# A change to a kernel

A Trainium2 kernel in raw Bass. Each change is traced through the code before it is run; then its result is given, and at the end why.

## The inputs

From the reference program:

~~~python
D_MODEL = 1024
BATCH = 1
SEQ = 512
DEPTH = 2
N_MIXERS = 2
N_RG_LAYERS = (DEPTH + 1) // 2
N_NSA_LAYERS = DEPTH // 2
RMS_EPS = 1e-6
D_FF = 4 * D_MODEL
D_RNN = D_MODEL
RG_BLOCKS = 4
RG_BLOCK_W = D_RNN // RG_BLOCKS
CONV_W = 4
RG_C = 8.0
N_HEADS = 16
HEAD_DIM = D_MODEL // N_HEADS
N_KV_GROUPS = 4
HEADS_PER_GROUP = N_HEADS // N_KV_GROUPS
CMP_LEN = 32
CMP_STRIDE = 16
CMP_RATIO = CMP_LEN // CMP_STRIDE
SLC_LEN = 64
N_SELECT = 16
WINDOW = 512
Q_BLOCK = 128
Q_COLS = N_HEADS * HEAD_DIM
KV_COLS = N_KV_GROUPS * HEAD_DIM
GATE_COLS = 3 * N_HEADS
NSA_IN_COLS = Q_COLS + 6 * KV_COLS + GATE_COLS
ALIBI_MAX = 8.0
NEG_INF = -1e30
FORCE_BONUS = 1e4
CHUNK = 64
D_FF_2 = 2816
NORM_EPS = 1e-6
A_HEADS = 4
A_QK_DIM = 64
A_V_DIM = 2 * A_QK_DIM
A_WIDTH = A_HEADS * A_V_DIM
A_COLS = 3 * A_WIDTH
B_HEAD_DIM = 64
B_WIDTH = D_MODEL - A_WIDTH
B_HEADS = B_WIDTH // B_HEAD_DIM
B_DECAY_RANK = 64
B_A_RANK = 64
B_GATE_RANK = 128
B_VRES_RANK = 32
B_LN_EPS = 64e-5
C_HEADS = 4
def setup_inputs(seed=0):
    out = dict(first_inputs(seed))
    for name, value in second_inputs(seed + 1).items():
        if name != "x":
            out[name + "_2"] = value
    return out
def setup_inputs(seed=0):
    import zlib
    import numpy as np
    out = dict(_drawn_inputs(seed))
    spreads = {}
    factors = {'rg_b_a': 34.253,
     'rg_b_x': 8.0,
     'nsa_b_gate': 8.0,
     'nsa_pe_k': 64.0,
     'nsa_pe_v': 5.154,
     'rwkv_w_up_2': 6.517}
    for name, (base, spread) in spreads.items():
        noise = np.random.default_rng([zlib.crc32(name.encode()), seed]).standard_normal(out[name].shape)
        drawn = base * np.exp(spread * noise) if base else spread * noise
        out[name] = __import__('jax').numpy.asarray(drawn.astype(out[name].dtype))
    for name, factor in factors.items():
        out[name] = (out[name] * factor).astype(out[name].dtype)
    return out
~~~

## The kernel

This version passes the check below. Parts that the changes do not touch are left out, as marked.

~~~python
from contextlib import ExitStack
import math
import concourse.bass as bass
from concourse import mybir
F32 = mybir.dt.float32
F32R = mybir.dt.float32r
ACT = mybir.ActivationFunctionType
ALU = mybir.AluOpType
AX = mybir.AxisListType
P = 128
S = 512
D = 1024
# ... lines 13 to 25 left out
def build(nc, a, out):
    ctx = ExitStack()
    with ctx:
# ... lines 29 to 43 left out
        tmp = sb("tmp", [P, 8, S])
# ... lines 45 to 52 left out
        pbank = [ctx.enter_context(nc.psum_tensor(f"bank{i}", [P, S], F32)) for i in range(8)]
        t_zone = nc.sbuf_base - AR * 4
        HC = S // 2
        th = nc.alloc_sbuf_tensor_at("th", [P, 4, 7, 2, HC], F32R, offset=t_zone)
        th_raw = nc.alloc_sbuf_tensor_at("th_raw", [P, 4, 7, 2, HC], F32, offset=t_zone)
        snap = arena[:, 4 * 7 * S:4 * 7 * S + S].rearrange("p (c n) -> p c n", c=2)
# ... lines 59 to 62 left out
        def tiles(at, n, w=S):
# ... lines 64 to 67 left out
        tiles_out = sem("tiles_out")
# ... lines 69 to 75 left out
        gate_done = sem("gate_done")
        prod_done = sem("prod_done")
        uhi_done = sem("uhi_done")
        ulo_done = sem("ulo_done")
        added = sem("added")
        silu_done = sem("silu_done")
# ... lines 82 to 99 left out
        LEFT, RIGHT = slice(0, S // 2), slice(S // 2, S)
# ... lines 101 to 103 left out
        seven_act, seven_dve = sem("seven_act"), sem("seven_dve")
# ... lines 105 to 108 left out
        def at(c, i, k):
            return c if i is None else i * k + c
# ... lines 111 to 142 left out
        FFN = {}
        def mlp(i):
            up = a["mlp_w_up"][i].rearrange("(k p) (c n) -> c p k n", p=P, n=256)
            down = a["mlp_w_down"][i].rearrange("(c k p) n -> c p k n", k=2, p=P)
            return dict(gu=1, groups=NG1, w=[up], down=down, swiglu=False, dst=x)
        def swi(l, i):
# ... lines 149 to 152 left out
            return dict(gu=2, groups=NG2, w=[g, u], down=down, swiglu=True, dst=fsum)
        SEVEN = {"f0": 4, "f1": 4, "s00": 3, "s01": 3, "s10": 3, "s11": 3}
        def seven(name, g):
            return name in SEVEN and SEVEN[name] <= g < FFN[name]["groups"]
# ... lines 157 to 160 left out
        PLAN = [("setup",), ("norm", None, 0, PG["mix"]), ("rg",), ("norm", None, 0, PG["ffn"]), ("ffn", "f0")]
        FFN["f0"] = mlp(0)
# ... lines 163 to 176 left out
        for step in PLAN:
# ... lines 178 to 226 left out
        before = [0]
        landed = []
        for n, (parts, outs) in enumerate(stream):
            before.append(before[-1] + outs)
            landed.append((landed[n - 2] if n > 1 else 0) + 16 * (1 if parts is None else len(parts)))
        TOTAL = len(stream)
        ffn_base, k = {}, 0
        for step in PLAN:
            if step[0] == "ffn":
                ffn_base[step[1]] = k
                k += FFN[step[1]]["groups"]
        norm_no = {i: sum(s_[0] == "norm" for s_ in PLAN[:i]) for i in range(len(PLAN))}
        owed_no = {i: sum(s_[0] in ("norm", "post") and s_[1] is not None for s_ in PLAN[:i]) for i in range(len(PLAN))}
        seven_base, act7_base, dve7_base, scaled_base, t_no = {}, {}, {}, {}, {}
        n7 = a7 = d7 = sc = 0
        for n_ in ffn_base:
            f_ = FFN[n_]
            seven_base[n_], act7_base[n_], dve7_base[n_], scaled_base[n_] = n7, a7, d7, sc
# ... lines 245 to 252 stand in the diff
            kinds = [s_[0] for s_ in PLAN]
            if stage and (always or (kinds[stage] not in ("norm", "post", "store")
                                     and kinds[stage - 1] != "norm")):
                for k in ("pe", "act", "dve", "pool"):
                    e.wait_ge(done[k], stage)
        def leave(e, k):
            e.drain().then_inc(done[k], 1)
        def load_chunk(e, n, i, dn, dt, src=None):
            parts = stream[n][0] if src is None else [(whole(src.shape[1], src.shape[2]), src)]
            if n >= 2:
# ... lines 263 to 265 left out
        def act_hi(e, n, i=None, dn=0, dt=0):
# ... lines 267 to 269 left out
            if n >= 2:
                e.wait_ge(tiles_out, at(before[n - 1], i, dt))
# ... lines 272 to 278 left out
        def three(pe, o, w_hi, w_lo, r_hi, r_lo, first, last):
            pe.matmul(o, w_hi, r_hi, start=first, stop=False)
            pe.matmul(o, w_hi, r_lo, start=False, stop=False)
            return pe.matmul(o, w_lo, r_hi, start=False, stop=last)
        def pe_chunk(pe, n, kt, mt, hi, lo, outs, free=None, i=None, dn=0, k0=0, first=True, last=True, off=0, ready=True):
# ... lines 284 to 286 left out
            for m in range(mt):
                if free:
                    free(m)
                for k in range(kt):
                    c = off + k * mt * P + m * P
                    ins = three(pe, outs(m), whi[:, s, c:c + P], wlo[:, s, c:c + P], hi[:, k0 + k, :], lo[:, k0 + k, :],
                                first and k == 0, last and k == kt - 1)
                ins.then_inc(tiles_out, 1)
        def pe_rows(pe, n, half, outs, free=None, behind=None):
            s = n % 2
            pe.wait_ge(lo_ready, n + 1)
            for t in range(QT):
                if free and half == 0:
                    free(t)
# ... lines 301 to 316 left out
        def ffn_walk(e, name, gu, dn, between=lambda g: None):
# ... lines 318 to 323 left out
            start = SEVEN[name] + 1 if name in SEVEN else 3
            turns = (G - 1 - start) // 2
            dt = before[n_gu(start + 2)] - before[n_gu(start)]
            gu(0, n_gu(0), None, 0, 0)
            for g in range(1, start):
                if name in SEVEN and 2 <= g < SEVEN[name]:
# ... lines 330 to 335 left out
                    dn(g - 1, n_dn(g - 1), i, 2 * per, dt)
            for g in range(start + 2 * turns, G):
                gu(g, n_gu(g), None, 0, 0)
                dn(g - 1, n_dn(g - 1), None, 0, 0)
            dn(G - 1, n_dn(G - 1), None, 0, 0)
        def token_steps(name, g):
            return TOKEN_STEPS[name][g] if name in TOKEN_STEPS else (0, 1, 2, 3) if g == 2 else ()
        def deferred(name, g):
            return seven(name, g) and g < FFN[name]["groups"] - 1
        def after_down(name, g):
# ... lines 346 to 358 stand in the diff
            return seven_base[name] + FFN[name]["gu"] * (g - SEVEN[name]) + c
        def pool_weights(e, name, g, c, n, i, dn):
            k = 2 * FFN[name]["gu"]
            y = seven_no(name, g, c)
            d = wsum[(y - seven_base[name]) % 2]
            e.wait_ge(loaded[n % 2], at(landed[n], i, dn * 8))
            if (y - seven_base[name]) % 2:
                e.wait_ge(tiles_out, before[chunk_gu(name, SEVEN[name]) - 1])
            if y > 1:
                e.wait_ge(xlo_ready, at(y - 1, i, k))
            e.tensor_tensor(d[:, XS3], quarter(n, 0, 0), quarter(n, 0, 1), ALU.subtract).then_inc(w_sum, 1)
# ... lines 370 to 372 left out
            e.tensor_tensor(d[:, XS2], quarter(n, 0, 1), quarter(n, 0, 0), ALU.subtract).then_inc(w_sum, 1)
            e.wait_ge(w_sum, at(4 * y + 3, i, 4 * k))
            e.tensor_tensor(d[:, XS4], quarter(n, 1, 0), d[:, XS2], ALU.subtract).then_inc(w_sum, 1)
        def act_weights(e, name, g, c, n, i, dn, dt, middle=None):
            k = 2 * FFN[name]["gu"]
            y = seven_no(name, g, c)
            e.wait_ge(tiles_out, at(before[n - 1], i, dt))
            e.wait_ge(w_sum, at(4 * y + 4, i, 4 * k))
            e.activation(whi[:, n % 2, :], raw[:, n % 2, :], ACT.Copy).then_inc(hi_ready, 1)
            if middle:
                middle()
            e.activation(x_hi[:, n % 2, :, :, :], wsum[(y - seven_base[name]) % 2], ACT.Copy).then_inc(xhi_ready, 1)
        def dve_weights_rest(e, name, g, c, n, i):
            k = 2 * FFN[name]["gu"]
            y = seven_no(name, g, c)
            e.wait_ge(xhi_ready, at(y + 1, i, k))
            e.tensor_tensor(x_lo[:, n % 2, :, :, :], wsum[(y - seven_base[name]) % 2], x_hi[:, n % 2, :, :, :].bitcast(F32), ALU.subtract)\
                .then_inc(xlo_ready, 1)
        def pe_seven(pe, name, g, c, n, half, free, i, dn):
# ... lines 392 to 428 stand in the diff
            for k in ks:
                e.scalar_tensor_tensor(th_raw[:, k, TB11].rearrange("p j n -> p (j n)"), x[:, k, :], gain(sec, g0 + k),
                                       rstd[:, :], ALU.mult, ALU.mult)
                ins = e.scalar_tensor_tensor(th_raw[:, k, TB21:TB22 + 1, 0, :], halves(x[:, 4 + k, :]),
                                             gain(sec, g0 + 4 + k), halves(rstd[:, :]), ALU.mult, ALU.mult)
                if k % 2:
                    ins.then_inc(t_scaled, 1)
        def pool_tokens(e, name):
            z = t_no[name]
            if not FFN[name]["swiglu"]:
                e.wait_ge(tiles_out, before[chunk_down(name, 0)] + 1)
            for h in range(2):
                v = [th_raw[:, 2 * h:2 * h + 2, t, 0, :] for t in range(7)]
                b12 = th_raw[:, 2 * h:2 * h + 2, TB11, 1, :]
                e.wait_ge(t_scaled, 2 * z + 2)
                e.tensor_tensor(v[T1], b12, v[TB11], ALU.subtract).then_inc(t_sum, 1)
                e.tensor_tensor(v[T3], v[TB22], b12, ALU.subtract).then_inc(t_sum, 1)
                e.wait_ge(t_sum, 8 * z + 4 * h + 1)
                e.tensor_tensor(v[T2], v[TB22], v[T1], ALU.subtract).then_inc(t_sum, 1)
                e.wait_ge(t_sum, 8 * z + 4 * h + 3)
                e.tensor_tensor(v[T4], v[TB21], v[T2], ALU.subtract).then_inc(t_sum, 1)
        TOKEN_STEPS = {name: {2: (0, 1), 3: (2, 3)} for name in ("f0", "f1")}
        def act_tokens(e, name, ks):
            z = t_no[name]
            for k in ks:
                e.wait_ge(t_sum, 8 * z + 4 * (k // 2) + 4)
                e.activation(th[:, k, :, 1, :], th_raw[:, k, :, 0, :], ACT.Copy).then_inc(t_hi, 1)
        def dve_tokens_rest(e, name, ks):
            z = t_no[name]
            for k in ks:
                e.wait_ge(t_hi, 4 * z + k + 1)
                e.tensor_tensor(th[:, k, :, 0, :], th_raw[:, k, :, 0, :], th[:, k, :, 1, :].bitcast(F32), ALU.subtract)\
# ... lines 461 to 469 left out
        def pe_ffn(pe, name, stage):
            f, b, bs = FFN[name], ffn_base[name], swi_base[name]
            def gu(g, n, i, dn, dt):
                half = 4 * (g % 2)
                for c in range(f["gu"]):
                    def free(m):
                        pe.wait_ge(added, at(8 * (b + g) + 2 * c + m - 3, i, 16))
                        if g == 1 and f["swiglu"] and 2 * c + m == 1:
                            pe_sum(pe, stage)
                        if g == 1 and 2 * c + m == 3:
                            pe.wait_ge(n_root, norm_no[stage])
                    if g == 0:
                        if c == 0:
                            pe_first(pe, n, stage, f["swiglu"])
                        continue
# ... lines 485 to 491 stand in the diff
                half = 4 * (g % 2)
                pe.wait_ge(ulo_done, at(2 * (b + g) + 2, i, 4))
                def free(m):
                    if m > 3:
                        pe.wait_ge(added, at(8 * (b + g) + m + 5, i, 16))
                pe_chunk(pe, n, 2, 8, u_hi, u_lo, lambda m: pbank[half + m % 4][:, :], free, i, dn, k0=2 * (g % 2))
            ffn_walk(pe, name, gu, down)
        def act_ffn(e, name):
            f, b, bs = FFN[name], ffn_base[name], swi_base[name]
            def weights(g, n, i, dn, dt):
                if seven(name, g):
                    act_weights(e, name, g, 0, n, i, dn, dt)
                else:
# ... lines 505 to 544 stand in the diff
                        swi_high(g, i, dt)
                    return
                e.wait_ge(tiles_out, at(after_down(name, g - 2), i, dt))
# ... lines 548 to 554 stand in the diff
                e.wait_ge(tiles_out, at(after_down(name, g - 2), i, dt))
                for j in range(2):
                    e.wait_ge(prod_done, at(2 * (bs + g) + 2, i, 4))
                    e.activation(u_hi[:, 2 * (g % 2) + j, :], tmp[:, 2 + j, :], ACT.Copy).then_inc(uhi_done, 1)
            def gu(g, n, i, dn, dt):
                if seven(name, g):
                    gu_seven(g, n, i, dn, dt)
                    return
                if f["swiglu"]:
                    if g > 0:
                        act_hi(e, n + 2, i, dn, dt)
                    for j in range(2):
                        e.wait_ge(gate_done, at(2 * (b + g) + j + 1, i, 4))
                        e.activation(tmp[:, j, :], tmp[:, j, :], ACT.Silu).then_inc(silu_done, 1)
                for j in range(2):
                    u = 2 * (g % 2) + j
                    e.wait_ge(*((prod_done, at(2 * (bs + g) + j + 1, i, 4)) if f["swiglu"] else
                                (gate_done, at(2 * (b + g) + j + 1, i, 4))))
                    if g > 0:
                        e.wait_ge(tiles_out, at(after_down(name, g - 2), i, dt))
                    if f["swiglu"]:
                        e.activation(u_hi[:, u, :], tmp[:, 2 + j, :], ACT.Copy).then_inc(uhi_done, 1)
                    else:
                        if g > 0:
                            e.wait_ge(ulo_done, at(2 * (b + g - 1) + j + 1, i, 4))
                        e.activation(tmp[:, 2 + j, :], tmp[:, j, :], ACT.Square)
                        e.activation(u_hi[:, u, :], tmp[:, j, :], ACT.Square).then_inc(uhi_done, 1)
                if g > 0 or not f["swiglu"]:
                    weights(g + 1, n + f["gu"] + 1, i, dn, dt)
            def down(g, n, i, dn, dt):
                if i is None and g == f["groups"] - 2:
                    e.preload_act_table_set(LOGEXP)
                if f["swiglu"] and seven(name, g + 2):
# ... lines 588 to 590 left out
            if f["swiglu"]:
                e.preload_act_table(ACT.Silu)
            ffn_walk(e, name, gu, down, lambda g: act_tokens(e, name, token_steps(name, g)))
        def pool_ffn(e, name):
            f, b = FFN[name], swi_base[name]
            def gu(g, n, i, dn, dt):
# ... lines 597 to 600 left out
                if f["swiglu"]:
                    for j in range(2):
                        e.wait_ge(silu_done, 2 * (b + g) + j + 1)
                        e.tensor_tensor(tmp[:, j, :], tmp[:, j, :], rstd[:, :], ALU.mult).then_inc(scaled, 1)
            def down(g, n, i, dn, dt):
                pass
            ffn_walk(e, name, gu, down, lambda g: pool_tokens(e, name) if g == 2 else None)
        def dve_ffn(e, name, stage):
            f, b, bs = FFN[name], ffn_base[name], swi_base[name]
            dst = f["dst"]
# ... lines 611 to 676 stand in the diff
                    u = 2 * (g % 2) + j
                    e.tensor_tensor(u_lo[:, u, :], tmp[:, 2 + j, :], u_hi[:, u, :].bitcast(F32),
                                    ALU.subtract).then_inc(ulo_done, 1)
            def gu(g, n, i, dn, dt):
                if seven(name, g):
                    gu_seven(g, n, i, dn, dt)
                    return
                half = 4 * (g % 2)
                for j in range(2):
                    e.wait_ge(tiles_out, at(before[n] + j + 1, i, dt))
                    if f["swiglu"]:
                        if g > 0:
                            e.wait_ge(prod_done, at(2 * (bs + g - 1) + j + 1, i, 4))
                        ins = e.tensor_tensor(tmp[:, j, :], pbank[half + j][:, :], rstd[:, :], ALU.mult)
                    else:
                        if g > 0:
                            e.wait_ge(uhi_done, at(2 * (b + g - 1) + j + 1, i, 4))
                        ins = e.scalar_tensor_tensor(tmp[:, j, :], pbank[half + j][:, :], 0.0, rstd[:, :], ALU.max,
                                                     ALU.mult)
                    ins.then_inc(gate_done, 1)
                if f["swiglu"]:
                    if g > 0:
                        dve_lo(e, n + 2, i, dn, dt)
                    if g == 1 and name in SEVEN:
                        dve_tokens(e, name, stage, (2, 3))
                    for j in range(2):
                        e.wait_ge(tiles_out, at(before[n + 1] + j + 1, i, dt))
                        e.wait_ge(scaled, scaled_base[name] + 2 * g + j + 1)
                        if g > 0:
                            e.wait_ge(ulo_done, at(2 * (b + g - 1) + j + 1, i, 4))
                        e.tensor_tensor(tmp[:, 2 + j, :], pbank[half + 2 + j][:, :], tmp[:, j, :], ALU.mult)\
                            .then_inc(prod_done, 1)
                if not (g == 1 and name in SEVEN):
                    u_low(g, i)
                if g == 0 and not f["swiglu"]:
                    dve_lo(e, n + f["gu"] + 1, i, dn, dt)
                if g == 0 and name in SEVEN:
                    dve_tokens(e, name, stage, (0, 1) if f["swiglu"] else (0, 1, 2, 3))
            def down(g, n, i, dn, dt):
# ... lines 716 to 718 left out
                first = 1 if early else 4
                for m in range(8):
                    if m == first and not final:
# ... lines 722 to 724 left out
                    if m == 3 and early and not deferred(name, g + 1):
                        u_low(g + 1, i)
                    e.wait_ge(tiles_out, at(before[n] + m + 1, i, dt))
                    if b + g > 0 or i is not None:
                        e.wait_ge(added, at(8 * (b + g) + m + 1, i, 16))
                    src = pbank[half + m % 4]
                    if f["swiglu"] and g == 0:
                        e.tensor_copy(dst[:, m, :], src[:, :]).then_inc(added, 1)
                    elif final and m == KT - 1 and not early_lo(stage):
                        e.tensor_tensor(dst[:, m, LEFT], dst[:, m, LEFT], src[:, LEFT], ALU.add).then_inc(tail_a, 1)
                        e.tensor_tensor(dst[:, m, RIGHT], dst[:, m, RIGHT], src[:, RIGHT], ALU.add).then_inc(added, 1)
                    else:
                        e.tensor_tensor(dst[:, m, :], dst[:, m, :], src[:, :], ALU.add).then_inc(added, 1)
                    if final and early_lo(stage) and m >= 2:
                        lo_tile(e, stage + 1, m - 2)
                    if m == 5 and g == 0 and name in SEVEN:
                        u_low(1, i)
                    if final and not early_lo(stage) and m == 1:
                        dve_lo(e, n + 1)
                if f["swiglu"] and seven(name, g + 2):
# ... lines 745 to 752 left out
        def final(e, stage, k):
            kind = PLAN[stage - 1][0]
            if kind == "setup":
                e.wait_ge(added, k + 1)
            elif kind == "ffn":
                name = PLAN[stage - 1][1]
                e.wait_ge(added, 8 * (ffn_base[name] + FFN[name]["groups"]) + k + 1)
# ... lines 760 to 770 left out
        def owed_bank(stage, part):
            swiglu = PLAN[stage - 1][0] == "ffn" and FFN[PLAN[stage - 1][1]]["swiglu"]
            return pbank[(5 if swiglu else 3) - (part == RIGHT)][:, part]
        def piece(t, n, q):
            return t[:, n % 2, q * 512:q * 512 + 512]
        def act_hi_piece(e, stage, q):
            n = ends[stage - 1] + 1
            e.wait_ge(loaded[n % 2], landed[n])
            e.wait_ge(tiles_out, before[n - 1])
# ... lines 780 to 788 left out
        def square(e, src, k, taken, n, signal):
            if k >= 3:
                e.wait_ge(taken, n + max(1, k - 3))
            e.activation(tmp[:, 4 + k % 3, :], src[:, k, :], ACT.Square).then_inc(signal, 1)
# ... lines 793 to 795 left out
        def act_owed(e, stage, chain):
# ... lines 797 to 804 left out
            e.activation(tmp[:, 4 + k % 3, LEFT], src[:, k, LEFT], ACT.Square).then_inc(f_sqa, 1)
            final(e, stage, k)
            e.activation(tmp[:, 4 + k % 3, RIGHT], src[:, k, RIGHT], ACT.Square).then_inc(f_sq, 1)
            for i, part in enumerate((LEFT, RIGHT)):
# ... lines 809 to 811 left out
        def act_norm(e, stage, chain):
            j = norm_no[stage]
            kind = PLAN[stage - 1][0]
            if PLAN[stage][1] is not None:
# ... lines 816 to 818 left out
                e.activation(h_hi[:, 0, LEFT], x[:, 0, LEFT], ACT.Copy, scale=gain(sec, g0)).then_inc(n_hi_a, 1)
                act_hi_piece(e, stage, 0)
                for k in range(KT):
                    e.wait_ge(x_new, KT * owed_no[stage] + k + 1)
                    if k == 0:
                        e.activation(h_hi[:, 0, RIGHT], x[:, 0, RIGHT], ACT.Copy, scale=gain(sec, g0)).then_inc(n_hi, 1)
# ... lines 825 to 847 left out
            else:
# ... lines 849 to 853 left out
                e.wait_ge(tiles_out, before[ends[stage - 1]])
# ... lines 855 to 880 left out
        def walks_two(stage):
            return PLAN[stage + 1][0] != "ffn" or FFN[PLAN[stage + 1][1]]["swiglu"]
# ... lines 883 to 912 left out
        def pe_owed(pe, stage):
            j = owed_no[stage]
            for part in (LEFT, RIGHT):
# ... lines 916 to 922 left out
                if part == LEFT:
# ... lines 924 to 966 left out
        def dve_owed_first(e, stage):
# ... lines 968 to 970 left out
            def scaled_part(part):
                if f:
                    e.scalar_tensor_tensor(tmp[:, 0, part], fsum[:, 0, part], gain(sec, g0), rstd[:, part],
                                           ALU.mult, ALU.mult).then_inc(f_scaled_a if part == LEFT else f_scaled, 1)
            def new_part(part):
                done = x_new_a if part == LEFT else x_new
                if f:
                    e.wait_ge(*((f_scaled_a, j) if part == LEFT else (f_scaled, KT * (j - 1) + 1)))
# ... lines 979 to 983 left out
            def low_part(part):
                e.wait_ge(*((n_hi_a, j + 1) if part == LEFT else (n_hi, KT * norm_no[stage] + 1)))
                e.scalar_tensor_tensor(h_lo[:, 0, part], x[:, 0, part], gain(nsec, n0), h_hi[:, 0, part].bitcast(F32),
                                       ALU.mult, ALU.subtract).then_inc(n_lo_a if part == LEFT else n_lo, 1)
            e.wait_ge(f_root, 2 * j + 1)
            scaled_part(LEFT)
            new_part(LEFT)
            e.wait_ge(f_root, 2 * j + 2)
            scaled_part(RIGHT)
            if f:
                low_part(LEFT)
            new_part(RIGHT)
            if not f:
                low_part(LEFT)
            dve_lo_piece(e, stage, 0)
            return lambda: low_part(RIGHT)
# ... lines 1000 to 1038 left out
        def pe_first(pe, n, stage, both=True):
            owed = PLAN[stage - 1][1] is not None
            def part(c, k, cut=slice(0, S)):
                s = (n + c) % 2
                if c == 1 and owed and k % 2 == 0:
                    pe.wait_ge(*((lo_ready, n + 2) if k == 6 else (w_lo, 3 * owed_no[stage - 1] + k // 2 + 1)))
                elif k == 0 and not (c == 1 and owed):
                    pe.wait_ge(lo_ready, n + c + 1)
                if cut == LEFT:
                    pe.wait_ge(n_lo_a, owed_no[stage - 1] + 1)
                elif c == 0:
                    pe.wait_ge(n_lo, KT * norm_no[stage - 1] + k + 1)
                for m in range(2):
                    w = k * 256 + m * P
                    ins = three(pe, pbank[2 * c + m][:, cut], whi[:, s, w:w + P], wlo[:, s, w:w + P], h_hi[:, k, cut],
                                h_lo[:, k, cut], k == 0 and cut != RIGHT, k == KT - 1)
                    if k == KT - 1:
                        ins.then_inc(tiles_out, 1)
# ... lines 1057 to 1076 left out
            part(0, 0, LEFT)
            part(0, 0, RIGHT)
# ... lines 1079 to 1113 left out
        def pe_setup(pe):
# ... lines 1115 to 1122 left out
            pe.wait_ge(added, 1)
            pe.transpose(pbank[0][:, 0:P], prow[:, 0, :], ident[:, :]).then_inc(setup_par, 1)
            pe.wait_ge(const2_in, 16 * sum(r > 0 for r, _, _ in ROWS))
            pe.wait_ge(added, 4)
# ... lines 1127 to 1135 left out
        def take_x(e, k):
# ... lines 1137 to 1139 left out
            ins.then_inc(added, 1)
# ... lines 1141 to 1153 left out
        def take_store(e, half, q, signal):
# ... lines 1155 to 1157 left out
            ins = e.activation(dst, src, ACT.Copy) if signal is store_act else e.tensor_copy(dst, src)
            ins.then_inc(signal, 1)
# ... lines 1160 to 1188 left out
        def dve_out(e, name, add, stage=None):
            n = where[name]
            for m in range(KT):
                e.wait_ge(tiles_out, before[n] + m + 1)
                if add:
                    ins = e.tensor_tensor(x[:, m, :], x[:, m, :], pbank[m][:, :], ALU.add)
                elif m == KT - 1:
                    e.tensor_copy(fsum[:, m, LEFT], pbank[m][:, LEFT]).then_inc(tail_a, 1)
                    ins = e.tensor_copy(fsum[:, m, RIGHT], pbank[m][:, RIGHT])
# ... lines 1198 to 1224 left out
        def gate_tile_done(e, i, m):
            g, b = RG_EV[i]
            if b == 3 and m == 1:
                e.wait_ge(tiles_out, before[where["rg_gates"] + g + 1])
            else:
                e.wait_ge(rg_pe, RG_COUNT[i] + m + 1)
        def pe_rg(pe, stage):
# ... lines 1232 to 1253 left out
            for c in range(4):
                def free(m):
                    pe.wait_ge(rg_sig, 8 + 2 * c + m + 1)
                pe_chunk(pe, where["rg_y"] + c, KT, 2, h_hi, h_lo, lambda m: pbank[2 * c + m][:, :], free)
# ... lines 1258 to 1270 left out
        def act_rg(e, chain):
# ... lines 1272 to 1301 left out
            e.activation(c8[:, 24:32], lam, ACT.Relu, scale=-1.0).then_inc(rg_c8, 1)
# ... lines 1303 to 1358 left out
            e.wait_ge(tiles_out, before[ny + 4])
# ... lines 1360 to 1363 left out
        def dve_rg(e, stage, chain):
# ... lines 1365 to 1370 left out
            def take_y(c):
                for t in (2 * c, 2 * c + 1):
                    e.wait_ge(tiles_out, before[ny + c] + t % 2 + 1)
# ... lines 1374 to 1385 left out
            def evict(t):
                e.wait_ge(tiles_out, before[n0 + t // 2] + t % 2 + 1)
# ... lines 1388 to 1533 left out
                unit_no[key] = len(unit_no)
        def head_of(n, hd):
            return 8 * (n // 2 // 4) + 4 * hd + n // 2 % 4
        def slope_of(h):
            return 2.0 ** (-8.0 * (h + 1) / HEADS)
        def pool_nsa_first(e, chain):
            chain(e.memset(fsum[:, :, :], 0.0))
            for h in range(2):
                r = slice(h * HD, h * HD + HD)
                e.dma_start(w1bd[0][r, :, r], NSA_SMALL[0][0][0].rearrange("(l d) e -> d l e", d=HD)).then_inc(small_in, 16)
        def pool_nsa_early(e, chain):
            last = FFN["f0"]["groups"] - 1
            e.wait_ge(tiles_out, before[chunk_gu("f0", last) + 1])
            e.wait_ge(gate_done, 2 * (ffn_base["f0"] + last) + 2)
            chain(e.memset(w2bd[:, :, :], 0.0))
            for z, (w1, w2, pe_) in enumerate(NSA_SMALL):
                for h in range(2):
                    r = slice(h * HD, h * HD + HD)
                    e.dma_start(w2bd[r, z, r], w2[0]).then_inc(small_in, 16)
                    e.dma_start(perow[0:CMP_LEN, z, r], pe_[0]).then_inc(small_in, 16)
            e.dma_start(gw[:, :, :], cols(nsa_in, D + 6 * 256, 48)).then_inc(small_in, 16)
            e.dma_start(bgate, a["nsa_b_gate"].rearrange("o n -> n o")).then_inc(small_in, 16)
            chain(e.iota(dist, pattern=[[1, S]], base=-3 * P, channel_multiplier=-1,
                         allow_small_or_imprecise_dtypes=True))
            chain(e.affine_select(out=dist, in_=dist, compare_op=ALU.is_ge, fill=BIG, base=3 * P,
                                  pattern=[[-1, S]], channel_multiplier=1))
            chain(e.iota(cdist[:, :, 0:NC], pattern=[[-P, QT], [CMP_STRIDE, NC]], base=CMP_LEN - 1,
# ... lines 1561 to 1626 left out
        def pe_nsa(pe, stage):
# ... lines 1628 to 1654 left out
            for c in range(10):
                def free(m):
                    if t + m >= 8:
                        pe.wait_ge(na_ev, t + m - 7)
                    if c == 7:
                        pe.wait_ge(*((na_gate, 1) if m == 0 else (na_act, 4)))
# ... lines 1661 to 1669 left out
                if c < 8:
                    pe_chunk(pe, n0 + c, KT, 2, h_hi, h_lo, lambda m: pbank[(t + m) % 8][:, :], free)
# ... lines 1672 to 1781 left out
        def act_nsa(e, chain):
# ... lines 1783 to 1794 left out
            for c in range(10):
                if c == 9:
                    for m in range(4):
                        e.wait_ge(tiles_out, before[n0 + c] + m + 1)
# ... lines 1799 to 1871 left out
        def dve_nsa(e, stage, chain):
# ... lines 1873 to 1876 left out
            for c in range(10):
                if c < 8:
                    for t in (2 * c, 2 * c + 1):
                        e.wait_ge(tiles_out, before[n0 + c] + t % 2 + 1)
# ... lines 1881 to 2091 left out
        def pe_even(pe, stage):
            n0 = where["even_a"]
            t = 0
            for c in range(6):
                def free(m):
                    if t + m >= 8:
                        pe.wait_ge(ev_q, t + m - 7)
                    if c == 2 and m == 1:
                        pe_sum(pe, stage)
# ... lines 2101 to 2107 left out
                if c < 4:
                    pe_chunk(pe, n0 + c, KT, 2, h_hi, h_lo, lambda m: pbank[(t + m) % 8][:, :], free)
                    t += 2
                else:
                    pe_rows(pe, n0 + c, c - 4, lambda m: pbank[m][:, :], free)
# ... lines 2113 to 2191 left out
        def act_even(e, chain):
            n0 = where["even_a"]
            for c in range(6):
                if c == 5:
                    for m in range(4):
                        e.wait_ge(tiles_out, before[n0 + c] + m + 1)
# ... lines 2198 to 2272 left out
        def dve_even(e, stage, chain):
# ... lines 2274 to 2283 left out
            for c in range(6):
                if c < 4:
                    for t in (2 * c, 2 * c + 1):
                        e.wait_ge(tiles_out, before[n0 + c] + t % 2 + 1)
# ... lines 2288 to 2317 left out
            def take_b(t):
                e.wait_ge(tiles_out, before[n1 + t // 2] + t % 2 + 1)
# ... lines 2320 to 2377 left out
        fr_dve = Steps("fr_dve", ["kmx", "kk", "lw", "c", "cp", "ka", "kp", "ka2", "al", "be", "kt", "bh", "kh",
                                  "rkr", "tokA", "rt", "ecl", "tokV", "bon"]
                       + ["m40", "m41", "m020", "d0", "m021", "d1", "m130", "m131"])
# ... lines 2381 to 2597 left out
        def out_hi_piece(e, q):
# ... lines 2599 to 2602 left out
            else:
                e.wait_ge(tiles_out, before[n - 1])
# ... lines 2605 to 2809 left out
        def do_fr(e, ins, name, p, chain=True):
# ... lines 2811 to 2813 left out
        def do_bk(e, ins, name, p, chain=True):
# ... lines 2815 to 2844 left out
        def dve_decayed(e, p, name):
            dst, src, made = {"bh": (bh, be, "be"), "kh": (kh, kt_, "kt")}[name]
            fr_dve.wait(e, made, p)
# ... lines 2848 to 3019 left out
        def pe_odd(pe, stage):
            pe_first(pe, where["odd"], stage)
            for h in range(C_H):
# ... lines 3023 to 3045 left out
                for t in range(4):
                    pe.wait_ge(od_g, 4 * h + t + 1)
                    for k in range(QT):
                        if t == 0:
                            pe.wait_ge(od_dve, 20 * h + k + 1)
                        ins = pe.matmul(pbank[t][:, k * P:S], rv[:, k, t * P:t * P + P], rp[:, k, 0:S - k * P],
                                        start=k == 0, stop=k == QT - 1, skip_group_check=True)
# ... lines 3053 to 3080 left out
        def act_odd(e, chain):
# ... lines 3082 to 3084 left out
            for h in range(C_H):
# ... lines 3086 to 3089 left out
                for m in range(QT):
                    e.wait_ge(tiles_out, before[vg[1]] + m + 1)
# ... lines 3092 to 3094 left out
                for t in range(4):
# ... lines 3096 to 3098 left out
                    e.activation(rg[:, t, :], rg[:, t, :], ACT.Silu).then_inc(od_s, 1)
# ... lines 3100 to 3117 left out
        def dve_odd(e, stage, chain):
            def take_qk(n, c, banks):
                for m in range(2):
                    e.wait_ge(tiles_out, before[n] + m + 1)
# ... lines 3122 to 3125 left out
            def take_g(h, n, t):
                for m in range(2):
                    e.wait_ge(tiles_out, before[n] + m + 1)
# ... lines 3129 to 3140 left out
            for h in range(C_H):
# ... lines 3142 to 3163 left out
                for c, n in enumerate(wo):
                    for m in range(4):
                        e.wait_ge(tiles_out, before[n] + m + 1)
# ... lines 3167 to 3170 left out
                        elif h == C_H - 1 and t == KT - 1:
                            for part in (LEFT, RIGHT):
                                chain(e.tensor_tensor(rout[:, 1, part], src[:, part], rrt[:, part], MUL))
                                ins = e.tensor_tensor(fsum[:, t, part], fsum[:, t, part], rout[:, 1, part], ALU.add)
                                if part == LEFT:
# ... lines 3176 to 3197 left out
        def _(pool):
            chain = Chain(pool, pool_step)
            for stage, step in enumerate(PLAN):
# ... lines 3201 to 3213 left out
                elif step[0] == "ffn" and (FFN[step[1]]["swiglu"] or step[1] in SEVEN):
                    pool_ffn(pool, step[1])
                    if step[1] == "f0":
                        pool_nsa_early(pool, chain)
                elif step[0] == "norm":
                    pool_norm(pool, stage, chain)
                    if PLAN[stage + 1] == ("ffn", "f0"):
# ... lines 3221 to 3311 left out
~~~

## The check

Each version is built for the chip and then run in the instruction-level simulator with its race detector on. The run must end, and the outputs must be finite and agree with the reference within bounds. A version can fail by a data race, a semaphore race, a deadlock, NaN or inf, wrong values, a read of memory that it has not written, or a refusal by the build. The simulator fills memory that was never written with NaN and refuses most reads of bytes that still belong to an earlier tile. The race detector takes semaphore waits and drains, with what follows from them, as order. Queue order serves between TensorE's matmuls and transposes, except in the row-tile case below; on another engine it does not order a compute instruction's write after an earlier compute instruction's read, whatever the distance. It also counts as data races, when nothing orders them, two engines on one PSUM bank and 32-partition quadrant, reads included; two matmuls from different row tiles of one tiling mode into one bank and quadrant; and two Pool instructions in which different Q7 cores both read or both write the same 16 partitions, the cores being counted from each operand's start partition. A wait on an engine's compute instruction covers its earlier compute instructions. Most reads of SBUF or PSUM bytes last written under another tensor's name are refused, padding included.

## Change 1, to the kernel above

~~~diff
--- before.py
+++ after.py
@@ -245,8 +245,8 @@
             t_no[n_] = sum(m_ in SEVEN for m_ in t_no)
             k7 = sum(seven(n_, g_) for g_ in range(f_["groups"]))
             n7 += k7 * f_["gu"]
-            a7 += k7 * (3 if f_["swiglu"] else 4)
-            d7 += k7 * (8 if f_["swiglu"] else 3)
+            a7 += k7 * (8 if f_["swiglu"] else 5)
+            d7 += k7 * (5 if f_["swiglu"] else 1)
             sc += 2 * (f_["groups"] - k7) if f_["swiglu"] else 0
         swi_base = {n_: b_ - sum(FFN[m_]["groups"] for m_ in FFN if not FFN[m_]["swiglu"]) for n_, b_ in ffn_base.items()}
         def enter(e, stage, always=False):
@@ -346,13 +346,14 @@
             return before[chunk_down(name, g) + 1]
         TB21, TB22, TB11, T1, T2, T3, T4 = range(7)
         XS2, XS3, XS4 = range(3)
-        PRODUCTS = (("m", 0, 0, TB11, 0), ("x", XS2, 0, T2, 1), ("x", XS3, 0, T3, 2), ("m", 0, 1, T1, 3),
-                    ("m", 4, 0, TB21, 0), ("m", 4, 1, T4, 2), ("x", XS4, 0, TB22, 3))
-        P_A, P_B, P_E, P_C, P_A2, P_E2, P_C2 = range(7)
+        PRODUCTS = (("m", 0, 0, TB11, 0), ("m", 0, 1, T1, 1), ("x", XS2, 0, T2, 0), ("m", 4, 0, TB21, 2),
+                    ("x", XS3, 0, T3, 0), ("x", XS4, 0, TB22, 1), ("m", 4, 1, T4, 0))
+        P_R1, P_Q1, P_R2, P_A, P_R3, P_Q2, P_R4 = range(7)
         def halves(t):
             return t.rearrange("p (j n) -> p j n", j=2)
-        def region(half, p):
-            return pbank[half + PRODUCTS[p][4]][:, LEFT]
+        def region(half, c, p):
+            r = PRODUCTS[p][4]
+            return pbank[half + (3 if c and r == 0 else r)][:, LEFT]
         def quarter(n, l, m):
             return raw[:, n % 2, :].rearrange("p (l k m c) -> p l m k c", l=2, k=4, m=2)[:, l, m]
         def seven_no(name, g, c):
@@ -392,37 +393,35 @@
             f, s = FFN[name], n % 2
             k = 2 * f["gu"]
             y = seven_no(name, g, c)
-            acts, dves = (3, 8) if f["swiglu"] else (4, 3)
+            acts, dves = (8, 5) if f["swiglu"] else (5, 1)
             a0, d0 = act7_base[name] + acts * (g - SEVEN[name]), dve7_base[name] + dves * (g - SEVEN[name])
             pe.wait_ge(lo_ready, at(n + 1, i, dn))
             for p, (src, q, m, t, r) in enumerate(PRODUCTS):
-                if p == P_B:
+                if p == P_R2:
                     pe.wait_ge(xlo_ready, at(y + 1, i, k))
-                if p <= P_C and c == 0:
-                    free(p)
+                if p == P_R1:
+                    free(3 if c else 0)
+                elif p in (P_Q1, P_A) and c == 0:
+                    free(r)
+                elif p == P_Q1:
+                    pe.wait_ge(gate_done, at(2 * (ffn_base[name] + g) + 2, i, 4))
                 elif p == P_A:
-                    pe.wait_ge(seven_act, at(a0 + 2, i, 2 * acts))
-                elif p == P_B:
                     pe.wait_ge(seven_dve, at(d0 + 1, i, 2 * dves))
-                elif p in (P_E, P_C):
-                    pe.wait_ge(gate_done, at(2 * (ffn_base[name] + g) + 1 + (p == P_C), i, 4))
-                elif p == P_A2:
-                    pe.wait_ge(seven_act, at(a0 + 2 * c + 1, i, 2 * acts))
-                elif p == P_E2:
-                    pe.wait_ge(seven_dve, at(d0 + 3 * c + 2, i, 2 * dves))
-                elif p == P_C2:
-                    pe.wait_ge(seven_dve, at(d0 + 3 * c + 3, i, 2 * dves))
+                else:
+                    kept = {P_R2: 1, P_Q2: 2, P_R3: 3, P_R4: 4}[p]
+                    pe.wait_ge(seven_act, at(a0 + 4 * c + kept, i, 2 * acts))
+                out = region(half, c, p)
                 for j in range(4):
                     if src == "m":
                         w = (q + j) * 256 + m * P
                         hi, lo = whi[:, s, w:w + P], wlo[:, s, w:w + P]
                     else:
                         hi, lo = x_hi[:, s, q, j, :], x_lo[:, s, q, j, :]
-                    first = j == 0 and p <= P_C
+                    first = j == 0 and p in (P_R1, P_Q1, P_A)
                     last = j == 3
-                    pe.matmul(pbank[half + r][:, LEFT], hi, th[:, j, t, 1, :], start=first, stop=False, skip_group_check=True)
-                    pe.matmul(pbank[half + r][:, LEFT], hi, th[:, j, t, 0, :], start=False, stop=False, skip_group_check=True)
-                    ins = pe.matmul(pbank[half + r][:, LEFT], lo, th[:, j, t, 1, :], start=False, stop=last, skip_group_check=True)
+                    pe.matmul(out, hi, th[:, j, t, 1, :], start=first, stop=False, skip_group_check=True)
+                    pe.matmul(out, hi, th[:, j, t, 0, :], start=False, stop=False, skip_group_check=True)
+                    ins = pe.matmul(out, lo, th[:, j, t, 1, :], start=False, stop=last, skip_group_check=True)
                 ins.then_inc(tiles_out, 1)
         def dve_tokens(e, name, stage, ks):
             sec, g0 = PLAN[stage - 1][2:4]
@@ -485,7 +484,7 @@
                     if seven(name, g):
                         if c == 0 and g == SEVEN[name]:
                             pe.wait_ge(t_lo, 4 * t_no[name] + 4)
-                        pe_seven(pe, name, g, c, n + c, half, free, i, dn)
+                        pe_seven(pe, name, g, c, n + c, half, lambda m: pe.wait_ge(added, at(8 * (b + g) + m - 3, i, 16)), i, dn)
                         continue
                     pe_chunk(pe, n + c, KT, 2, h_hi, h_lo, lambda m: pbank[half + 2 * c + m][:, :], free, i, dn)
             def down(g, n, i, dn, dt):
@@ -505,40 +504,48 @@
                     act_hi(e, n, i, dn, dt)
             def gu_seven(g, n, i, dn, dt):
                 half = 4 * (g % 2)
-                acts = 3 if f["swiglu"] else 4
-                a0 = act7_base[name] + acts * (g - SEVEN[name])
+                func = ACT.Silu if f["swiglu"] else ACT.Relu
+                dves = 5 if f["swiglu"] else 1
+                d0 = dve7_base[name] + dves * (g - SEVEN[name])
+                def made(c, p):
+                    e.wait_ge(tiles_out, at(before[n + c] + p + 1, i, dt))
+                    return region(half, c, p)
+                def keep(c, p, d):
+                    e.activation(d, made(c, p), ACT.Copy).then_inc(seven_act, 1)
+                def rectify(d):
+                    return e.activation(d, d, func)
+                def first():
+                    if f["swiglu"]:
+                        e.wait_ge(prod_done, at(2 * (bs + g - 1) + 2, i, 4))
+                    else:
+                        e.wait_ge(uhi_done, at(2 * (b + g - 1) + 2, i, 4))
+                    keep(0, P_R1, tmp[:, 0, LEFT])
                 if f["swiglu"]:
-                    func = ACT.Silu
+                    act_weights(e, name, g, 1, n + 1, i, dn, dt, first)
                 else:
-                    func = ACT.Relu
-                def keep(c):
-                    e.wait_ge(tiles_out, at(before[n + c] + P_A + 1, i, dt))
-                    if c == 0:
-                        e.wait_ge(gate_done, at(2 * (b + g - 1) + 2, i, 4))
-                    else:
-                        e.wait_ge(prod_done, at(2 * (bs + g - 1) + 2, i, 4))
-                    e.activation(snap[:, c, :], region(half, P_A), ACT.Copy).then_inc(seven_act, 1)
+                    first()
+                keep(0, P_Q1, snap[:, 0, :])
+                keep(0, P_R2, tmp[:, 0, RIGHT])
+                if f["swiglu"] and deferred(name, g - 1):
+                    swi_high(g - 1, i, dt)
+                e.wait_ge(seven_dve, at(d0 + 1, i, 2 * dves))
+                rectify(tmp[:, 0, LEFT])
+                keep(0, P_R3, tmp[:, 1, RIGHT])
+                e.wait_ge(gate_done, at(2 * (b + g) + 1, i, 4))
+                rectify(tmp[:, 1, RIGHT])
+                e.wait_ge(gate_done, at(2 * (b + g) + 2, i, 4))
+                ins = rectify(tmp[:, 0, RIGHT])
                 if f["swiglu"]:
-                    act_weights(e, name, g, 1, n + 1, i, dn, dt, lambda: keep(0))
-                    if deferred(name, g - 1):
-                        swi_high(g - 1, i, dt)
-                else:
-                    keep(0)
-                e.wait_ge(tiles_out, at(before[n] + P_A2 + 1, i, dt))
-                if f["swiglu"]:
-                    e.wait_ge(prod_done, at(2 * (bs + g - 1) + 2, i, 4))
-                else:
-                    e.wait_ge(uhi_done, at(2 * (b + g - 1) + 2, i, 4))
-                e.activation(tmp[:, 0, LEFT], region(half, P_A2), func).then_inc(seven_act, 1)
-                e.wait_ge(gate_done, at(2 * (b + g) + 1, i, 4))
-                ins = e.activation(tmp[:, 1, :], tmp[:, 1, :], func)
+                    ins.then_inc(silu_done, 1)
+                ins = e.activation(tmp[:, 1, LEFT], made(0, P_R4), func)
                 ins.then_inc(silu_done if f["swiglu"] else seven_act, 1)
                 if f["swiglu"]:
+                    e.wait_ge(ulo_done, at(2 * (b + g - 1) + 2, i, 4))
+                    keep(1, P_R1, tmp[:, 2, LEFT])
                     act_hi(e, n + 2, i, dn, dt)
-                    keep(1)
-                e.wait_ge(gate_done, at(2 * (b + g) + 2, i, 4))
-                ins = e.activation(tmp[:, 0, RIGHT], tmp[:, 0, RIGHT], func)
-                ins.then_inc(silu_done if f["swiglu"] else seven_act, 1)
+                    keep(1, P_Q1, snap[:, 1, :])
+                    keep(1, P_R2, tmp[:, 2, RIGHT])
+                    keep(1, P_R3, tmp[:, 3, RIGHT])
                 weights(g + 1, n + f["gu"] + 1, i, dn, dt)
                 if f["swiglu"]:
                     if not deferred(name, g):
@@ -548,7 +555,7 @@
                 for j in range(2):
                     u = 2 * (g % 2) + j
                     e.wait_ge(ulo_done, at(2 * (b + g - 1) + j + 1, i, 4))
-                    e.wait_ge(seven_act, at(a0 + 4, i, 2 * acts))
+                    e.wait_ge(seven_act, at(act7_base[name] + 5 * (g - SEVEN[name]) + 5, i, 10))
                     e.activation(tmp[:, 2 + j, :], tmp[:, j, :], ACT.Square)
                     e.activation(u_hi[:, u, :], tmp[:, j, :], ACT.Square).then_inc(uhi_done, 1)
             def swi_high(g, i, dt):
@@ -611,66 +618,46 @@
             e.wait_ge(n_root, norm_no[stage])
             def gu_seven(g, n, i, dn, dt):
                 half = 4 * (g % 2)
-                acts, dves = (3, 8) if f["swiglu"] else (4, 3)
-                a0, d0 = act7_base[name] + acts * (g - SEVEN[name]), dve7_base[name] + dves * (g - SEVEN[name])
-                def step(k):
-                    e.wait_ge(seven_dve, at(d0 + k, i, 2 * dves))
-                def part(c, p):
+                acts = 8 if f["swiglu"] else 5
+                a0 = act7_base[name] + acts * (g - SEVEN[name])
+                def kept(k):
+                    e.wait_ge(seven_act, at(a0 + k, i, 2 * acts))
+                def joined(c, p, k, d, signal):
                     e.wait_ge(tiles_out, at(before[n + c] + p + 1, i, dt))
-                    return region(half, p)
-                def joined(c):
-                    e.wait_ge(seven_act, at(a0 + 2 * c + 1, i, 2 * acts))
-                    e.tensor_tensor(snap[:, c, :], part(c, P_B), snap[:, c, :], ALU.add).then_inc(seven_dve, 1)
-                def last_quarter(c, meanwhile=None):
+                    kept(4 * c + k)
+                    e.tensor_tensor(d, region(half, c, p), d, ALU.add).then_inc(signal, 1)
+                def inner(c, signal):
+                    kept(4 * c + 4)
                     d = tmp[:, 2 * c + 1, RIGHT]
-                    if c == 0 and not f["swiglu"]:
-                        e.wait_ge(uhi_done, at(2 * (b + g - 1) + 2, i, 4))
-                    src = part(c, P_E)
-                    step(3 * c + 1)
-                    third = tmp[:, 7, LEFT] if meanwhile else d
-                    e.tensor_tensor(third, src, snap[:, c, :], ALU.add).then_inc(seven_dve, 1)
-                    if meanwhile:
-                        meanwhile()
-                        e.wait_ge(ulo_done, at(2 * (b + g - 1) + 2, i, 4))
-                    src = part(c, P_C)
-                    step(3 * c + 2)
-                    e.tensor_tensor(d, src, third, ALU.add).then_inc(seven_dve, 1)
-                def outer(c, p, d, signal):
-                    e.tensor_tensor(d, part(c, p), snap[:, c, :], ALU.add).then_inc(signal, 1)
+                    e.tensor_tensor(d, d, snap[:, c, :], ALU.add).then_inc(signal, 1)
+                late = deferred(name, g - 1)
                 if f["swiglu"]:
-                    if deferred(name, g - 1):
+                    if late:
                         products(g - 1, i)
                     dve_lo(e, n + 1, i, dn, dt)
-                joined(0)
-                last_quarter(0)
-                if f["swiglu"]:
                     dve_weights_rest(e, name, g, 1, n + 1, i)
-                elif deferred(name, g - 1):
-                    u_low(g - 1, i)
-                outer(0, P_E2, tmp[:, 1, LEFT], gate_done)
-                outer(0, P_C2, tmp[:, 0, RIGHT], gate_done)
+                joined(0, P_A, 1, tmp[:, 0, LEFT], seven_dve)
+                if late:
+                    u_low(g - 1, i, (0,))
+                inner(0, gate_done)
+                if late:
+                    u_low(g - 1, i, (1,))
+                joined(0, P_Q2, 3, tmp[:, 0, RIGHT], gate_done)
                 if not f["swiglu"]:
                     return
-                if deferred(name, g - 1):
-                    u_low(g - 1, i, (0,))
                 dve_lo(e, n + 2, i, dn, dt)
-                joined(1)
-                last_quarter(1, (lambda: u_low(g - 1, i, (1,))) if deferred(name, g - 1) else None)
-                src = part(1, P_A2)
-                e.wait_ge(seven_act, at(a0 + 2, i, 2 * acts))
-                e.tensor_tensor(tmp[:, 2, LEFT], src, tmp[:, 0, LEFT], ALU.mult)
-                outer(1, P_E2, tmp[:, 3, LEFT], seven_dve)
-                outer(1, P_C2, tmp[:, 2, RIGHT], seven_dve)
+                joined(1, P_A, 1, tmp[:, 2, LEFT], seven_dve)
+                inner(1, seven_dve)
+                joined(1, P_Q2, 3, tmp[:, 2, RIGHT], seven_dve)
+                e.wait_ge(tiles_out, at(before[n + 1] + P_R4 + 1, i, dt))
+                e.wait_ge(silu_done, at(2 * (bs + g) + 2, i, 4))
+                e.tensor_tensor(tmp[:, 3, LEFT], region(half, 1, P_R4), tmp[:, 1, LEFT], ALU.mult).then_inc(seven_dve, 1)
                 if not deferred(name, g):
                     products(g, i)
             def products(g, i):
-                d0 = dve7_base[name] + 8 * (g - SEVEN[name])
-                e.wait_ge(silu_done, at(2 * (bs + g) + 1, i, 4))
-                e.wait_ge(seven_dve, at(d0 + 7, i, 16))
-                e.tensor_tensor(tmp[:, 3, :], tmp[:, 3, :], tmp[:, 1, :], ALU.mult).then_inc(prod_done, 1)
-                e.wait_ge(silu_done, at(2 * (bs + g) + 2, i, 4))
-                e.wait_ge(seven_dve, at(d0 + 8, i, 16))
-                e.tensor_tensor(tmp[:, 2, RIGHT], tmp[:, 2, RIGHT], tmp[:, 0, RIGHT], ALU.mult).then_inc(prod_done, 1)
+                e.wait_ge(seven_dve, at(dve7_base[name] + 5 * (g - SEVEN[name]) + 5, i, 10))
+                e.tensor_tensor(tmp[:, 2, :], tmp[:, 2, :], tmp[:, 0, :], ALU.mult).then_inc(prod_done, 1)
+                e.tensor_tensor(tmp[:, 3, RIGHT], tmp[:, 3, RIGHT], tmp[:, 1, RIGHT], ALU.mult).then_inc(prod_done, 1)
             def u_low(g, i, js=(0, 1)):
                 for j in js:
                     e.wait_ge(uhi_done, at(2 * (b + g) + j + 1, i, 4))
~~~

### Trace

1. Hunks in order.
   - Counts: `a7` 3/4 to 8/5, `d7` 8/3 to 5/1 (swiglu / plain), for `seven_act`, `seven_dve`.
   - `PRODUCTS` reordered. `region(half, c, p)`: place 0 becomes bank 3 when `c` is 1.
   - `pe_seven`: new waits, start only on `P_R1, P_Q1, P_A`.
   - `gu` on PE: `free` becomes a lambda over `added` with `m-3`.
   - ACT `gu_seven`: copies into `tmp[0..3]` and `snap`, in-place `rectify`, R4 straight from PSUM.
   - Plain squares wait for `+5` with period 10.
   - DVE `gu_seven`, `products`, `u_low` placement rewritten; `tmp[:, 7, LEFT]` no longer used.

2. Algebra. Call the old products A, B (XS2·T2), E (XS3·T3), C (T1), A2 (TB21), E2 (T4), C2 (XS4·TB22). The old outputs were A+A2; A+B+C+C2; A+B+E+E2; A+B+E+C. In the new version R1=A, R2=A+B, R3=A+B+E, R4=A+B+E+E2 accumulate in one bank; Q1=C, Q2=C+C2 in bank 1; A2 alone in bank 2. `tmp[0,LEFT]` = A + A2, `tmp[0,RIGHT]` = (A+B)+(C+C2), `tmp[1,RIGHT]` = (A+B+E)+C, `tmp[1,LEFT]` = R4. All four agree, in the same places.

3. Accumulation flags. Does a start clear a live sum? The Trainium skill's PSUM page says a first matmul clears the whole bank on the quadrants written. R uses bank 0 (bank 3 for c=1), Q bank 1, A bank 2, with one start each, so no start lands in another sum's bank. A read between R1 and R2 leaves the bits set, so R2 adds.

4. Counts per group, swiglu. ACT keeps R1, Q1, R2, R3 for each c: 8. DVE `seven_dve`: A(0)=1, A(1)=2, inner(1)=3, Q2(1)=4, R4 product=5. `gate_done`: inner(0), Q2(0), two. `silu_done`: `rectify(tmp[:, 0, RIGHT])` and R4, two. `prod_done`: two. Plain: four keeps plus R4 give 5; A gives 1; `gate_done` two. Loop periods `2 * acts`, `2 * dves`, 10 match two groups.

5. PE against readers, c=0, g=3, half=4. R1 takes `free(0)`: `added` at 8(b+3)-3. Tile 4 of down(1) brings `added` to 8+8(b+1)+5 = 8(b+3)-3, so bank 4 is free. Q1 and A take `free(1)`, `free(2)` likewise. R2 waits kept 1, R3 kept 3, R4 kept 4, Q2 kept 2: each is ACT's copy from that same bank.

6. c=1. R1 goes to bank 7 under `free(3)` = 8(b+3), tile 7 of down(1). ACT may still read R4 in bank 4, a different bank. Q1 reuses bank 5 after `gate_done` second, the DVE read of Q2; A reuses bank 6 after `seven_dve` d0+1. R2, Q2, R3, R4 wait for kept 5, 6, 7, 8. No two engines meet on a bank.

7. Plain f0 never takes `free(3)` in seven groups. Can down(g) tile 3 write bank half+3 before down(g-2) tile 7 is read? `free` in `down` guards only m > 3. PE waits first for `ulo_done` at 2(b+g)+2; DVE issues `u_low(g)` in gu(g+1), or in down(g-1) for the last g, both after down(g-2). The check lets that wait cover DVE's earlier instructions, the tile 7 add among them. Closed.

8. down(g) over bank 0's R4, read by ACT. Swiglu: DVE waits `silu_done` second before the R4 product, then products, `uhi_done`, `ulo_done`. Plain: `seven_act` +5 precedes the squares. Closed on both.

9. `tmp[0]`, `tmp[1]` reuse by ACT. Swiglu `first` waits `prod_done` of g-1, second, which covers DVE's reads of tmp 0 and 1 in products and in the R4 product. Plain waits its own `uhi_done`, so both earlier Square reads are complete. The later writes in the group follow that wait.

10. `tmp[2]`, `tmp[3]` reuse. ACT waits `ulo_done` of g-1, second, before `keep(1, P_R1, ...)`, and `u_low` itself waited `uhi_done`, so ACT's `swi_high` read is covered too. DVE writes `tmp[:, 3, LEFT]` after its own `u_low` read: is queue order all there is? No: DVE waits kept(5) in `joined(1, P_A...)`, which ACT reaches only after its `ulo_done` wait. Ordered through semaphores.

11. `snap`. `snap[0]` is written with kept 2 and read in `inner` after kept 4. The next group's write follows ACT's wait for `gate_done` first of this group. `snap[1]`: inner(1) precedes products, and the next group starts with `prod_done`. `pool_nsa_early` waits `gate_done` last, after inner(0) read `snap[0]`; f0 has no c=1.

12. In-place rectify. `tmp[0,LEFT]` waits d0+1, `tmp[1,RIGHT]` waits gate first, `tmp[0,RIGHT]` gate second. No read of a value before its join. The unsignalled Silus are earlier ACT instructions than the signalled R4, so `silu_done` second covers them. `products` waits d0+5 for tmp 2 and 3 written by DVE itself, and DVE has already waited `silu_done`. `swi_high` waits `prod_done` second, covering the R4 product as well.

13. Deadlock, swiglu middle group with g-1 deferred. DVE: products(g-1), `dve_lo(n+1)` after ACT's whi copy, then `dve_weights_rest` after ACT's x_hi copy. ACT between them needs only `prod_done` and PE's R1. PE's R2 needs xlo of c=0, made in down(g-2). ACT keeps Q1 and R2, runs `swi_high(g-1)`, then waits d0+1. DVE's A needs kept 1 and the A tile: available. DVE's `u_low` half 0 needs `uhi_done`, issued before ACT's wait. R3 kept, inner, `u_low` half 1, Q2 kept order, gate second: ACT resumes, R4 arrives on kept 4.

14. Second half. ACT's `ulo_done` second is already sent. `keep(1, P_R1)` needs `lo_ready` n+2, from `dve_lo(n+1)`. `act_hi(n+2)` waits chunk n, whose PE waits are all met; DVE's `dve_lo(n+2)` waits on that and not the reverse. PE's c=1 xlo came at step 13. `weights(g+1)` waits chunk n+1, which needs keeps 5 to 8, all issued before it, and no later DVE step. No cycle shows. First seven group: g-1 is normal, its `u_low` already done in its own gu. Last group: `products` runs at the end and `u_low` in down's m==3.

15. Plain order: squares(g) wait `ulo_done` of g-1, issued by DVE inside gu(g) after A and inner, whose kept values ACT made earlier. R4 uses ACT only. No cycle.

16. Operands: ACT and DVE read PSUM fp32, each DVE instruction has at most one PSUM input, widths are 256 throughout, no GpSimd access to PSUM. Lines 588 to 590, 597 to 600 and 745 to 752 are left out; nothing printed shows a stale name there.

17. Weighing. No fault was met. The riskiest access is PE's restart of bank 1 by c=1 Q1 while Q2 of c=0 is live, closed by `pe.wait_ge(gate_done, at(2 * (ffn_base[name] + g) + 2, i, 4))`; next is bank half+3 in f0, closed by the `ulo_done` wait in `down`. The forecast is a pass, with the remaining doubt in the unprinted lines.

Verdict before the run: it passes the check (chance of passing: 86 in 100).

### Result

The version passed the check. It also gave the right result on a Trainium2 chip.

## Why change 1 passed

A near version deadlocked:

~~~text
DeadlockException: Deadlock detected!
simulate(): machine quiescent with 20 timeline(s) still parked — deadlock:
  core 0 I-1118: parked on SemWait { wait: SyncWait { sync_type: semaphore, id: 104, ant_name: Some("tiles_out"), wait_mode: sem_ge_imm, wait_value: Some(283), wait_reg: None }, receive_overhead_ns: 8 }
  core 0 I-16324: parked on SemWait { wait: SyncWait { sync_type: semaphore, id: 119, ant_name: Some("ulo_done"), wait_mode: sem_ge_imm, wait_value: Some(34), wait_reg: None }, receive_overhead_ns: 12 }
[cut]
~~~

From that version to this one (the hunks that bear on the fault; 8 others are left out):

~~~diff
--- before.py
+++ after.py
@@ -621,12 +623,12 @@
                 def kept(k):
                     e.wait_ge(seven_act, at(a0 + k, i, 2 * acts))
-                def joined(c, p, k, d):
+                def joined(c, p, k, d, signal):
                     e.wait_ge(tiles_out, at(before[n + c] + p + 1, i, dt))
                     kept(4 * c + k)
-                    e.tensor_tensor(d, region(half, c, p), d, ALU.add).then_inc(seven_dve, 1)
-                def inner(c):
+                    e.tensor_tensor(d, region(half, c, p), d, ALU.add).then_inc(signal, 1)
+                def inner(c, signal):
                     kept(4 * c + 4)
                     d = tmp[:, 2 * c + 1, RIGHT]
-                    e.tensor_tensor(d, d, snap[:, c, :], ALU.add).then_inc(seven_dve, 1)
+                    e.tensor_tensor(d, d, snap[:, c, :], ALU.add).then_inc(signal, 1)
                 late = deferred(name, g - 1)
                 if f["swiglu"]:
@@ -635,17 +637,17 @@
                     dve_lo(e, n + 1, i, dn, dt)
                     dve_weights_rest(e, name, g, 1, n + 1, i)
-                joined(0, P_A, 1, tmp[:, 0, LEFT])
+                joined(0, P_A, 1, tmp[:, 0, LEFT], seven_dve)
                 if late:
                     u_low(g - 1, i, (0,))
-                inner(0)
+                inner(0, gate_done)
                 if late:
                     u_low(g - 1, i, (1,))
-                joined(0, P_Q2, 3, tmp[:, 0, RIGHT])
+                joined(0, P_Q2, 3, tmp[:, 0, RIGHT], gate_done)
                 if not f["swiglu"]:
                     return
                 dve_lo(e, n + 2, i, dn, dt)
-                joined(1, P_A, 1, tmp[:, 2, LEFT])
-                inner(1)
-                joined(1, P_Q2, 3, tmp[:, 2, RIGHT])
+                joined(1, P_A, 1, tmp[:, 2, LEFT], seven_dve)
+                inner(1, seven_dve)
+                joined(1, P_Q2, 3, tmp[:, 2, RIGHT], seven_dve)
                 e.wait_ge(tiles_out, at(before[n + 1] + P_R4 + 1, i, dt))
                 e.wait_ge(silu_done, at(2 * (bs + g) + 2, i, 4))
~~~

`gate_done` is counted across all feed-forwards: a normal group's ACT part waits for `at(2 * (b + g) + j + 1, i, 4)`, with `b` the groups of every earlier one. So each seven group must still add two. `inner(0, gate_done)` and `joined(0, P_Q2, 3, tmp[:, 0, RIGHT], gate_done)` do that.

In the near version `joined` and `inner` always increment `seven_dve`. f0 has 4096/256 = 16 groups, of which 4 to 15 are seven groups, so it leaves `gate_done` at 8 instead of 32, the value that `pool_nsa_early` waits for after f0 in the printed kernel. In the next feed-forward `b` is 16. DVE's group 0 raises the count to 10, while ACT waits for 33. ACT then never signals `uhi_done`, so DVE's `u_low(0)` never signals `ulo_done`.

The message fits: `ulo_done` 34 is the value of PE's `at(2 * (b + g) + 2, i, 4)` in `down` for b = 16, g = 0. That this is PE is likely, since the message names no engine; the parked `gate_done` wait is not among the printed lines. The rule comes from the code: a cumulative wait needs every increment its formula counts.

The trace in hindsight. No step that bears on the fault is false. One detail of step 16 is too broad: widths are 256 for the PSUM operands, but `products` works on `tmp[:, 2, :]`, which is 512 wide; nothing rests on it. Step 4 decided it: "`gate_done`: inner(0), Q2(0), two" is the count the near version lacks. Apart from `pool_nsa_early` in step 11, the trace checked it only within the seven groups and never carried it to the next feed-forward's base, where the near version hangs; steps 13 to 15 look for cycles among the groups of one feed-forward only. Steps 13 and 14 rest partly on left-out lines, for the c=0 weights made in `down` and for `early`. The pass settles these and the doubt left in step 17 for the simulator, and the chip's right result was obtained too.

To carry over. When a rewrite moves increments from one semaphore to another, check every wait whose value is computed from a running base, including those in later phases that the rewritten block never reaches.
